# A change to a kernel

A Trainium2 kernel in Tile. Each change is traced through the code before it is run; then its result is given, and at the end why.

## The inputs

From the reference program:

~~~python
D_MODEL = 1024
BATCH = 1
SEQ = 2048
DEPTH = 2
DEC_BATCH = 8
DEC_SEQ = 4
PAST_LEN = 4096
PAGE_SIZE = 128
N_A_LAYERS = DEPTH // 2
N_B_LAYERS = DEPTH - N_A_LAYERS
EXPAND = 2
BRANCH_WIDTH = EXPAND * D_MODEL
A_HEADS = 4
A_KEY_WIDTH = D_MODEL // 2
A_HEAD_DK = A_KEY_WIDTH // A_HEADS
A_HEAD_DV = BRANCH_WIDTH // A_HEADS
A_GATE_RANK = 16
A_GATE_NORMALIZER = 16.0
A_CHUNK = 64
A_IN_WIDTH = 2 * A_KEY_WIDTH + 2 * BRANCH_WIDTH + A_GATE_RANK
B_HEAD_DIM = 64
B_HEADS = BRANCH_WIDTH // B_HEAD_DIM
B_KV_HEADS = 4
B_GROUP = B_HEADS // B_KV_HEADS
B_KV_WIDTH = B_KV_HEADS * B_HEAD_DIM
B_IN_WIDTH = 2 * BRANCH_WIDTH
WINDOW = 128
SWA_BLOCK = 128
ROPE_THETA = 10000.0
RMS_EPS = 1e-6
kernel_name = 'yoco_gla_swa_sink_decoder_step'
_drawn_inputs = setup_inputs
def setup_inputs(seed: int = 0) -> dict:
    key = jax.random.key(seed)
    ks = jax.random.split(key, 24)
    def nrm(k, shape, scale):
        return jax.random.normal(k, shape, jnp.float32) * scale
    win_buf = min(WINDOW, PAST_LEN)
    return {
        'x_prompt': nrm(ks[0], (BATCH, SEQ, D_MODEL), 1.0),
        'x_sample': nrm(ks[1], (DEC_BATCH, DEC_SEQ, D_MODEL), 1.0),
        'state_gla': nrm(ks[2], (N_A_LAYERS, DEC_BATCH, A_HEADS, A_HEAD_DK, A_HEAD_DV), 0.5),
        'cache_swa_k': nrm(ks[3], (DEC_BATCH, win_buf, B_KV_HEADS, B_HEAD_DIM), 1.0),
        'cache_swa_v': nrm(ks[4], (DEC_BATCH, win_buf, B_KV_HEADS, B_HEAD_DIM), 1.0),
        'a_norm': 1.0 + nrm(ks[5], (N_A_LAYERS, D_MODEL), 0.02),
        'a_w_in': nrm(ks[6], (N_A_LAYERS, D_MODEL, A_IN_WIDTH), D_MODEL ** -0.5),
        'a_w_gate2': nrm(ks[7], (N_A_LAYERS, A_GATE_RANK, A_KEY_WIDTH), A_GATE_RANK ** -0.5),
        'a_b_gate': nrm(ks[8], (N_A_LAYERS, A_KEY_WIDTH), 0.1),
        'a_out_norm': 1.0 + nrm(ks[9], (N_A_LAYERS, A_HEAD_DV), 0.02),
        'a_w_out': nrm(ks[10], (N_A_LAYERS, BRANCH_WIDTH, D_MODEL), BRANCH_WIDTH ** -0.5),
        'kv_norm': 1.0 + nrm(ks[11], (D_MODEL,), 0.02),
        'w_k': nrm(ks[12], (D_MODEL, B_KV_WIDTH), D_MODEL ** -0.5),
        'w_v': nrm(ks[13], (D_MODEL, B_KV_WIDTH), D_MODEL ** -0.5),
        'k_norm': 1.0 + nrm(ks[14], (B_HEAD_DIM,), 0.02),
        'b_norm': 1.0 + nrm(ks[15], (N_B_LAYERS, D_MODEL), 0.02),
        'b_w_in': nrm(ks[16], (N_B_LAYERS, D_MODEL, B_IN_WIDTH), D_MODEL ** -0.5),
        'b_q_norm': 1.0 + nrm(ks[17], (N_B_LAYERS, B_HEAD_DIM), 0.02),
        'b_sinks': nrm(ks[18], (N_B_LAYERS, B_HEADS), 0.5),
        'b_w_out': nrm(ks[19], (N_B_LAYERS, BRANCH_WIDTH, D_MODEL), BRANCH_WIDTH ** -0.5),
    }
def setup_inputs(seed=0):
    import zlib
    import numpy as np
    out = dict(_drawn_inputs(seed))
    spreads = {}
    factors = {'a_out_norm': 5.524,
     'kv_norm': 2.755,
     'k_norm': 2.936,
     'b_norm': 8.0,
     'b_q_norm': 8.0,
     'b_sinks': 58.857}
    for name, (base, spread) in spreads.items():
        noise = np.random.default_rng([zlib.crc32(name.encode()), seed]).standard_normal(out[name].shape)
        drawn = base * np.exp(spread * noise) if base else spread * noise
        out[name] = __import__('jax').numpy.asarray(drawn.astype(out[name].dtype))
    for name, factor in factors.items():
        out[name] = (out[name] * factor).astype(out[name].dtype)
    return out
~~~

## The kernel

This version passes the check below. Parts that the changes do not touch are left out, as marked.

~~~python
from contextlib import ExitStack
import numpy as np
import concourse.bass as bass
import concourse.tile as tile
from concourse import mybir
from concourse.masks import make_identity
F32 = mybir.dt.float32
F16 = mybir.dt.float16
BF16 = mybir.dt.bfloat16
U8 = mybir.dt.uint8
AF = mybir.ActivationFunctionType
ALU = mybir.AluOpType
# ... lines 13 to 15 left out
P = 128
D = 1024
SEQ = 2048
NCH = SEQ // P
NBL = 4
KT = D // P
AH, DK, DV = 4, 128, 512
RANK = 16
HD = 64
NKV = 4
GRP = 8
NS, TS = 8, 4
SMP = NS * TS
# ... lines 29 to 33 left out
SU = 1024.0
SW = 1024.0
DESC = 1.0 / (SU * SW)
# ... lines 37 to 41 left out
VB = 8.0
PSH = 55.0
NW = 12
NG = 2
# ... lines 46 to 48 left out
def build(tc, i, o):
    nc = tc.nc
    ctx = ExitStack()
    with ctx:
# ... lines 53 to 55 left out
        dr = ctx.enter_context(tc.tile_pool(name="dr", bufs=1, space=DRAM))
        _body(tc, nc, cp, sb, ps, dr, i, o)
def _body(tc, nc, cp, sb, ps, dr, i, o):
# ... lines 59 to 62 left out
    def T(tag, shape, dt, bufs=None):
        return sb.tile(shape, dt, tag=tag, name=nm(tag), **({} if bufs is None else {"bufs": bufs}))
    def PT(tag, shape, dt=F32, bufs=1):
# ... lines 66 to 72 stand in the diff
    idf = C("idf", [P, P], F32)
# ... lines 74 to 87 stand in the diff
    dve.memset(rms, 1.0)
    dve.memset(rms.rearrange("p (b t) -> p b t", t=TS)[:, :, 0:1], 0.0)
    one_b = C("one_b", [P, 1], F32)
    dve.memset(one_b, 1.0)
    def gain_tile(tag, src, n, sc):
        t = C(tag, [P, n], F32)
        nc.scalar.dma_start(t, src.rearrange("(k p) -> p k", p=P))
        g = C(tag + "s", [P, n], F32)
# ... lines 96 to 151 left out
    kvS = C("kvS", [SMP, 2, NKV, HD], F32)
    hsd = dr.tile([SMP, D], F32, tag="hsd", name="hsd")
    rtd = dr.tile([P, NCH, 4, HD], F32, tag="rtd", name="rtd")
    ogd = [dr.tile([P, 16, 2, P], F16, tag=f"ogd{c}", name=f"ogd{c}") for c in range(NCH)]
    ogd2 = [dr.tile([P, 16, 2, P], F16, tag=f"oge{c}", name=f"oge{c}") for c in range(NCH)]
    hd = [dr.tile([P, D], F32, tag=f"hd{c}", name=f"hd{c}") for c in range(NCH)]
    def weave(main, fill):
        main, fill = list(main), list(fill)
        done = 0
        for n, f in enumerate(main):
            f()
            upto = len(fill) * (n + 1) // len(main)
            for g in fill[done:upto]:
                g()
            done = upto
        for g in fill[done:]:
            g()
    def rsqrt(ss, n, a, b, k=1):
        m = T("rs_m", [P, 8], F32, 4)
        r = T("rs_r", [P, 8], F32, 6)
# ... lines 172 to 185 stand in the diff
            self.parts, self.gs, self.kts = parts, gs, list(kts)
        def steps(self):
            return [lambda half=half: self.load(half) for half in range(2)]
        def load(self, half):
            ncol, gs = self.ncol, self.gs
            if self.t is None:
# ... lines 192 to 198 stand in the diff
                    src[half * nk * P : (half + 1) * nk * P].rearrange("(k p) c -> p k c", p=P),
                )
            for n in range(nk):
# ... lines 202 to 208 stand in the diff
    class Cols:
        def __init__(self, w, c0, ncol, gs, ng):
            self.per = 1024 // ncol
            self.units = []
            for u in range(w.shape[0] // P // self.per):
                k0 = u * self.per
                self.units.append(Unit([(0, ncol, w[k0 * P : (k0 + self.per) * P, c0 : c0 + ncol])], ncol, gs, [(k0 + n) % ng for n in range(self.per)]))
        def steps(self):
            return [f for u in self.units for f in u.steps()]
# ... lines 218 to 222 left out
    def proj_steps(out, lhs, rhs, nk, per=4):
        todo = [(k, n, a, b) for k in range(nk) for n, (a, b) in enumerate(PASSES)]
        box = []
        def step(part):
            if not box:
                box.append(out())
            for k, n, a, b in part:
                mm(box[0], lhs(k, a), rhs(k, b), start=k == 0 and n == 0, stop=k == nk - 1 and n == 2)
        return [lambda part=todo[x : x + per]: step(part) for x in range(0, len(todo), per)], box
    def norm_T(xh, n, dst):
        junk = T("og", [P, 512], BF16, 1)
        ss = T("ss", [P, 3], F32, 4)
        for half in range(2):
            act(junk[:n], xh[half], AF.Square, accum_out=ss[:n, half : half + 1])
        dve.tensor_tensor(ss[:n, 2:3], ss[:n, 0:1], ss[:n, 1:2], ALU.add)
        r = rsqrt(ss[:n, 2:3], n, 1.0 / D / SU / SU, EPS / SU / SU)
        for half in range(2):
            x = xh[half]
# ... lines 241 to 247 stand in the diff
    wg_raw = T("E", [P, KT, RANK], F32, 2)
    nc.sync.dma_start(wg_raw, i["a_w_in"][0, :, 5120:5136].rearrange("(k p) c -> p k c", p=P))
# ... lines 250 to 259 stand in the diff
        for k in range(KT):
            mm(pg[p0 : p0 + 2 * RANK, :n], wg[:, k, :], u[:, k, 0, :], start=k == 0, stop=False)
            mm(pg[p0 : p0 + RANK, :n], wg[:, k, :RANK], u[:, k, 1, :], start=False, stop=k == KT - 1)
        act(dst, pg[p0 : p0 + 2 * RANK, :n], AF.Copy, scale=DESC)
    def logs(g, w, h, n, mask, bt):
        pz = PT("tr", [P, 512], bufs=2)
        mm(pz[:, :n], w[:, h * P : (h + 1) * P], g, start=True, stop=True)
# ... lines 267 to 298 left out
        w.qk = [
            Unit([(0, P, w_in[u * 512 : u * 512 + 512, h * P : (h + 1) * P]), (P, P, w_in[u * 512 : u * 512 + 512, 512 + h * P : 512 + (h + 1) * P])], 256, gs_a, range(u * 4, u * 4 + 4))
            for u in range(2)
        ]
# ... lines 303 to 307 left out
    class Blk:
# ... lines 309 to 314 left out
                st, box = proj_steps(lambda: PT("pj", [P, 512], bufs=2), w, lambda k, b: uT[self.j][:, k, b, :], KT)
# ... lines 316 to 329 left out
                st, box = proj_steps(lambda: PT("pj", [P, 512], bufs=2), lambda k, a: uT[self.j][:, k, a, c * P : (c + 1) * P], w, KT)
# ... lines 331 to 342 left out
        def level_steps(self):
            def diag():
                S = self.S = T("S", [P, 512], F32, 1)
# ... lines 346 to 356 left out
            def level(li, m):
                bt, S, qT, kT = self.bt, self.S, self.q, self.k
# ... lines 359 to 361 left out
                E = T("E", [P, 512], F32, 2)
# ... lines 363 to 375 left out
                X = T("X", [P, 2, 512], F16, 2)
# ... lines 377 to 393 left out
        def decay_steps(self):
            def qe_():
# ... lines 396 to 400 left out
                qe = self.qe = T("qe", [P, 2, 512], F16, NG)
                split((qe[:, 0], qe[:, 1]), E0)
            def ke_():
                E1 = T("E", [P, 512], F32, 2)
                bc = self.bt.rearrange("p (c t) -> p c t", t=P)
                dve.tensor_tensor(E1.rearrange("p (c t) -> p c t", t=P), bc[:, :, P - 1 : P].to_broadcast([P, 4, P]), bc, ALU.subtract)
                act(E1, E1, AF.Exp, scale=1.0 / 16)
# ... lines 408 to 414 stand in the diff
                Sh = self.Sh = T("Sh", [P, 2, 512], F16, NG)
                split((Sh[:, 0], Sh[:, 1]), self.S, SST / (SQ * SQ))
            return [qe_, ke_, sh_]
        def chunk_steps(self, c):
            s = slice(c * P, (c + 1) * P)
            h, j = self.h, self.j
            first = j == 0 and c == 0
            last = j == NBL - 1 and c == 3
            box = {}
            def kv():
                v = self.v[c]
                pkv = PT("kv", [P, 512])
# ... lines 427 to 454 left out
            def norm():
                po = box["po"]
                og = box["og"] = T("og", [P, 512], F32, 1)
                ss = T("ss", [P, 3], F32, 4)
                act(og, po, AF.Square, accum_out=ss[:, 0:1])
                k2 = (2.0 / (DESC * SOG)) ** 2
                r = rsqrt(ss[:, 0:1], P, k2 / DV, k2 * EPS * OA * OA * DK)
                dve.scalar_tensor_tensor(og, po, r[:, 0:1], self.sg[c], ALU.mult, ALU.mult)
            return [kv, out, upd, norm, lambda: spill_og(box["og"], ogd[j * 4 + c], h)]
    state = [None]
# ... lines 465 to 471 stand in the diff
        nc.sync.dma_start(dst[:, h * 4 : (h + 1) * 4], ot)
    def sproj_steps(tiles, nk, act_hi_lo):
        box = []
        def one(x, w):
            if not box:
                box.append(PT("pj", [P, 512], bufs=2)[:, : len(tiles) * SMP].rearrange("p (x t) -> p x t", t=SMP))
# ... lines 478 to 483 left out
    class SampleA:
        def __init__(self, h, w):
            self.h, self.w = h, w
        def proj_steps(self):
            w = self.w
            st, box = sproj_steps([w.q, w.k] + w.v.cols(4) + w.g.cols(4), KT, lambda: uTs)
            def fin():
                pp = box[0]
                self.qkv = T("sqk", [P, 6, SMP], F32, 1)
                act(self.qkv, pp[:, :6], AF.Copy, scale=DESC * SQ)
                sg = self.sg = T("ssg", [P, 4, SMP], F32, 1)
                act(sg, pp[:, 6:], AF.Tanh, scale=0.5 * DESC)
                dve.scalar_tensor_tensor(sg, sg, 1.0, pp[:, 6:], ALU.add, ALU.mult)
            return st + [fin]
        def steps(self):
# ... lines 499 to 502 left out
            bx = {}
# ... lines 504 to 506 left out
            def diag():
# ... lines 508 to 512 left out
                S = bx["S"] = T("S", [96, SMP], F32, 1)
# ... lines 514 to 519 left out
            def level(li, m):
                bt, S = bx["bt"], bx["S"]
# ... lines 522 to 525 left out
                E = T("E", [P, SMP], F32, 2)
# ... lines 527 to 532 left out
                X = dup3(T("X", [P, 2, 3, SMP], F16, 2), E)
# ... lines 534 to 538 left out
            def mid():
                bt, S = bx["bt"], bx["S"]
                qs, ks = self.qkv[:, 0, :], self.qkv[:, 1, :]
                Sh = bx["Sh"] = T("Sh", [96, SMP], F16, NG)
# ... lines 543 to 554 left out
            def stack():
                bt = bx["bt"]
                ks = self.qkv[:, 1, :]
                E1 = T("E", [P, SMP], F32, 2)
                E3 = T("E", [P, 3, SMP], F32, 2)
                dve.tensor_tensor(b3(E1), b3(bt)[:, :, TS - 1 : TS].to_broadcast([P, NS, TS]), b3(bt), ALU.subtract)
                act(E1, E1, AF.Exp, scale=1.0 / 16)
                s3 = [P, 3, SMP]
                dve.tensor_tensor(E3, E1.unsqueeze(1).to_broadcast(s3), ks.unsqueeze(1).to_broadcast(s3), ALU.mult)
                vd = T("X", [P, 4, 3, SMP], F32, 2)
                act(vd, self.qkv[:, 2:].unsqueeze(2).to_broadcast([P, 4, 3, SMP]), AF.Copy)
# ... lines 566 to 574 stand in the diff
                vst = bx["vst"] = T("ke", [96, 512], F16, NG)
                act(vst, pv_, AF.Copy)
                dve.tensor_tensor(vst[64:96], pv_[64:96], vst[64:96], ALU.subtract)
                bx["po"] = PT("o", [SMP, 512], bufs=2)
                mm(bx["po"], bx["Sh"], vst, start=True, stop=False)
            def seq(b):
                sr = T("og", [P, 512], F32, 1)
# ... lines 582 to 587 left out
                dve.tensor_scalar(km, bx["kst"], bm[:, b : b + 1], None, ALU.mult)
                pkv = PT("kv", [P, 512])
# ... lines 590 to 594 left out
            def fin():
                po = bx["po"]
                ob = T("og", [SMP, 512], F32, 1)
                ss = T("ss", [P, 3], F32, 4)
                act(ob, po, AF.Square, accum_out=ss[:SMP, 0:1])
                k2 = (2.0 / (DESC * SOG)) ** 2
                r = rsqrt(ss[:SMP, 0:1], SMP, k2 / DV, k2 * EPS * OA * OA * DK)
# ... lines 602 to 608 stand in the diff
            return [diag, lambda: level(0, 2), lambda: level(1, 1), mid, stack] + [lambda b=b: seq(b) for b in range(NS)] + [fin]
    hw = {0: head_weights(0)}
    for f in u_steps(0):
        f()
    for u in hw[0].qk:
        for f in u.steps():
            f()
    for f in hw[0].v.steps() + hw[0].g.steps():
# ... lines 617 to 673 left out
    def out_steps(wo, half, ogs, finish, c):
        ot = []
        def load():
            for q in range(4):
                t = T(("sg", "v")[c % 2], [P, 4, 2, P], F16, 4)
                nc.sync.dma_start(t, ogs[c][:, q * 4 : q * 4 + 4])
                ot.append(t)
        st, box = proj_steps(lambda: PT("pj", [P, 512], bufs=2), lambda k, a: ot[k // 4][:, k % 4, a, :], wo, 16)
        return [load] + st + [lambda: finish(half, c, box[0])]
    def out_sample(wo, half, finish_s):
        st, box = sproj_steps(wo.cols(4), 16, lambda: ogTs[0])
        def fin():
            t = T("ssg", [P, 4, SMP], F32, 1)
# ... lines 687 to 693 stand in the diff
        cs = slice(half * 512, half * 512 + 512)
        rows = slice(c * P, (c + 1) * P)
# ... lines 696 to 719 left out
    def run(steps):
        for f in steps:
            f()
    wo = out_w(i["a_w_out"][0], 0, gs_o)
    run(wo.steps())
    weave(prev_tail, [f for c in range(3) for f in out_steps(wo, 0, ogd, a_finish, c)])
    rope_tables()
    wo1 = out_w(i["a_w_out"][0], 1, gs_o)
    for c in range(3, NCH):
        run(out_steps(wo, 0, ogd, a_finish, c))
        if c == 12:
            run(wo1.steps())
    run(out_sample(wo, 0, a_finish_s))
    def rope_mul(eng, t1, t2, src, ct, st):
        H2 = HD // 2
        sh = list(src.shape)
        hs = [sh[0], sh[1], H2]
        eng.tensor_tensor(t1, src, ct.unsqueeze(1).to_broadcast(sh), ALU.mult)
# ... lines 738 to 748 stand in the diff
        def __init__(self, g):
            self.kvu = Unit([(0, HD, i["w_k"][:, g * HD : (g + 1) * HD]), (HD, HD, i["w_v"][:, g * HD : (g + 1) * HD])], P, gs_kv, range(KT))
            self.kv = lambda kt, hl, s=ALL: self.kvu(kt, hl, s)
            self.q = Cols(i["b_w_in"][0], g * 512, 512, gs_b, KT)
            self.g = Cols(i["b_w_in"][0], BW + g * 512, 512, gs_b, KT)
        def steps(self):
            return self.q.steps() + self.kvu.steps() + self.g.steps()
    class BBlk:
        def __init__(self, g, c, w, prev):
            self.g, self.c, self.w = g, c, w
            self.prev = prev if c > 0 else None
        def steps(self):
            g, c, w = self.g, self.c, self.w
# ... lines 762 to 773 stand in the diff
                sq = T("E", [P, 512], F32, 2)
                act(sq, qs, AF.Square)
                dve.tensor_reduce(ss, h3(sq), AX.X, ALU.add)
                r = rsqrt(ss, P, 1.0 / HD, EPS, 8)
                qn = T("qT", [P, 512], F32, 1)
                dve.tensor_tensor(h3(qn), h3(qs), r.unsqueeze(2).to_broadcast([P, 8, HD]), ALU.mult)
                q1 = self.q1 = T("kT", [P, 512], F32, 1)
                q2 = T("S", [P, 512], F32, 1)
# ... lines 782 to 787 stand in the diff
                act(jk[:, :HD], pkv[:, :HD], AF.Square, accum_out=ssk[:, 0:1])
                V = Vt[c % 4]
                split((V[:, 0, :HD], V[:, 1, :HD]), pkv[:, HD:], DESC * VB)
                r = rsqrt(ssk[:, 0:1], P, 1.0 / HD, EPS / DESC / DESC)
                kn = T("kn", [P, HD], F32, 2)
                dve.tensor_scalar(kn, pkv[:, :HD], r[:, 0:1], None, ALU.mult)
# ... lines 794 to 798 left out
                if c == NCH - 1:
                    nc.sync.dma_start(o["ckp"][0, :, g, :], t1)
                    vf = T("kn", [P, HD], F32, 2)
                    act(vf, pkv[:, HD:], AF.Copy, scale=DESC)
                    nc.sync.dma_start(o["cvp"][0, :, g, :], vf)
                KK = KKt[c % 2]
                split((KK[:, 0, :HD], KK[:, 0, HD:]), t1)
                pool.tensor_copy(KK[:, 1, :HD], KK[:, 0, :HD])
                self.KK, self.V = KK, V
# ... lines 808 to 815 stand in the diff
            def gate():
                sg = self.sg = T("sg", [P, 512], F32, 4)
                act(sg, gb[0], AF.Tanh, scale=0.5 * DESC)
                dve.scalar_tensor_tensor(sg, sg, 1.0, gb[0], ALU.add, ALU.mult)
            def q_split():
                q1 = h3(self.q1)
# ... lines 822 to 836 stand in the diff
            def maxima(hp):
                if hp == 0:
                    bx["mx"] = T("mx", [P, GRP], F32, 2)
                kvs = self.kvs
                pm = PT("lev", [P, 2, 256])
                lo = (2 - len(kvs)) * P
                for z in range(2):
                    h = hp * 2 + z
                    for n, (Kb, _) in enumerate(kvs):
                        n2 = n + 2 - len(kvs)
                        mm(pm[:, z, n2 * P : (n2 + 1) * P], self.Q1[:, h, :], Kb[:, 0], start=True, stop=True)
                for z in range(2):
                    h = hp * 2 + z
                    jk = T("jk2", [P, 256], BF16, 1)
                    hh = g * GRP + h
                    dve.tensor_tensor_reduce(
                        jk[:, lo:], pm[:, z, lo:], madd.rearrange("p a b -> p (a b)")[:, lo:], 1.0, sink8[:, hh : hh + 1], ALU.add, ALU.max, bx["mx"][:, h : h + 1]
                    )
            def shift():
                nm_ = self.QL[:, :, HD]
                dve.tensor_scalar(nm_, bx["mx"], -1.0, PSH, ALU.mult, ALU.add)
                es = bx["es"] = T("es", [P, GRP], F32, 2)
                dve.tensor_tensor(es, sink8[:, g * GRP : (g + 1) * GRP], nm_, ALU.add)
# ... lines 860 to 866 stand in the diff
                kvs = self.kvs
                if n >= len(kvs):
                    return
                Kb = kvs[n][0]
                pst = PT("o", [P, 4, P], bufs=2)
                hs = slice(hh * 4, hh * 4 + 4)
                mm(pst, Kb[:, 0], self.Q1[:, hs, :], start=True, stop=False)
                mm(pst, Kb[: HD + 1, 1], bx["Q2"][: HD + 1, hs, :], start=False, stop=True)
                pe = T("st", [P, 4, P], F32, 2)
                dve.tensor_tensor(pe, pst, mT[:, n + 2 - len(kvs), :].unsqueeze(1).to_broadcast([P, 4, P]), ALU.add)
                act(pe, pe, AF.Exp, scale=0.125)
                ph = T("v", [P, 2, 4, P], F16, 4)
                split((ph[:, 0], ph[:, 1]), pe)
                bx[hh, n] = ph
            def values(hh):
                kvs = self.kvs
                if hh == 0:
                    bx["og"] = T("og", [P, 512], F32, 1)
                    bx["rv"] = T("rv", [P, GRP], F32, 2)
                og, rv, es = bx["og"], bx["rv"], bx["es"]
                po = PT("kv", [P, 4, HD + 1])
                nn = len(kvs) * 3
                for h in range(4):
                    x = 0
                    for n, (_, Vb) in enumerate(kvs):
                        for a, b in PASSES:
                            mm(po[:, h, :], bx[hh, n][:, a, h, :], Vb[:, b, :], start=x == 0, stop=x == nn - 1)
                            x += 1
                d = T("dn", [P, 4], F32, 2)
                rs = slice(hh * 4, hh * 4 + 4)
                dve.scalar_tensor_tensor(d, po[:, :, HD], 2.0**20, es[:, rs], ALU.mult, ALU.add)
                dve.reciprocal(rv[:, rs], d)
# ... lines 899 to 908 stand in the diff
        def proj_steps(self):
            w = self.w
            st, box = sproj_steps([w.kv] + w.q.cols(4) + w.g.cols(4), KT, lambda: uTs)
            def fin():
                pp = box[0]
                qk = self.qk = T("sqk", [P, 5, SMP], F32, 1)
                act(qk, pp[:, :5], AF.Copy)
                sg = self.sg = T("ssg", [P, 4, SMP], F32, 1)
                act(sg, pp[:, 5:], AF.Tanh, scale=0.5 * DESC)
                dve.scalar_tensor_tensor(sg, sg, 1.0, pp[:, 5:], ALU.add, ALU.mult)
            return st + [fin]
        def steps(self):
            g, N = self.g, SMP
            bx = {}
            e = lambda t: t.unsqueeze(1)
            smo = ogTs
            def norm():
                if g == 0:
# ... lines 927 to 978 stand in the diff
                kc = T("st", [P, NS, HD], F32, 2)
                nc.sync.dma_start(kc, i["cache_swa_k"][:, :, g, :].rearrange("b j d -> j b d"))
                vc = T("st", [P, NS, HD], F32, 2)
                nc.sync.dma_start(vc, i["cache_swa_v"][:, :, g, :].rearrange("b j d -> j b d"))
                KC = T("ke", [P, NS, 2, HD], F16, NG)
                split((KC[:, :, 0], KC[:, :, 1]), kc)
                VC = bx["VC"] = T("ke", [P, NS, 2, HD], F16, NG)
# ... lines 986 to 993 stand in the diff
                f2 = lambda t: t.rearrange("p b r t -> p (b r t)")
                Q1, Q2, Kc, Kn, VC, Vn = (bx[x] for x in ("Q1", "Q2", "Kc", "Kn", "VC", "Vn"))
                pS = PT("o", [P, 160], bufs=2)
                for b4 in range(4):
                    b = tq * 4 + b4
                    out = pS[b4 * 32 : b4 * 32 + 32, :P]
                    mm(out, fl(Q1[:, b]), Kc[:, b, :], start=True, stop=False)
                    mm(out, fl(Q2[:, b]), Kc[:HD, b, :], start=False, stop=True)
# ... lines 1002 to 1008 stand in the diff
                dve.tensor_scalar(mx[:, 1:2], mx[:, 0:1], -0.125, None, ALU.mult)
                act(sm, sm, AF.Exp, scale=0.125, bias=mx[:, 1:2], accum_out=mx[:, 2:3])
                act(mx[:, 3:4], sk, AF.Exp, scale=0.125, bias=mx[:, 1:2])
# ... lines 1012 to 1020 stand in the diff
                split((Pc[:SMP, 1, 0], Pc[:SMP, 1, 1]), r4(pP[:SMP, 1, :]))
                pO = PT("kv", [P, GRP // 2, 4, TS])
                for b4 in range(4):
                    b = tq * 4 + b4
                    for pr in range(2):
                        out = pO[pr * HD : (pr + 1) * HD, :, b4, :]
                        rr = lambda t: t.rearrange("p (x z) t -> p z x t", z=2)[:, pr]
                        for n, (a, z) in enumerate(PASSES):
                            mm(out, VC[:, b, z, :], rr(Pc[:, 0, a, b4]), start=n == 0, stop=False)
                        for n, (a, z) in enumerate(PASSES):
                            mm(out, Vn[:, z, :], rr(Pc[:SMP, 1, a, b4]), start=False, stop=n == 2)
                of = T("skn2", [P, GRP // 2, 16], F32, 1)
# ... lines 1033 to 1065 stand in the diff
        cs = slice(half * 512, half * 512 + 512)
        hr = T("E", [P, 512], F32, 2)
        nc.sync.dma_start(hr, hd[c][:, cs])
# ... lines 1069 to 1071 left out
    def b_finish_s(half, pt):
        cs = slice(half * 512, half * 512 + 512)
        hr = T("E", [SMP, 512], F32, 2)
        nc.sync.dma_start(hr, hsd[:, cs])
# ... lines 1076 to 1082 stand in the diff
    wo1 = out_w(i["b_w_out"][0], 1, None)
    for c in range(3, NCH):
        run(out_steps(wo, 0, ogd2, b_finish, c))
        if c == 10:
            run(wo1.steps())
    run(out_sample(wo, 0, b_finish_s))
    for c in range(NCH):
# ... lines 1090 to 1112 left out
    for tq in range(2):
# ... lines 1114 to 1148 left out
def kernel(**inputs):
# ... lines 1150 to 1155 left out
    feed.update(consts())
    for name, a in feed.items():
        arrays[f"in_{name}_dram"] = a
# ... lines 1159 to 1165 stand in the diff
~~~

## The check

Each version is built for the chip and then run in the instruction-level simulator with its race detector on. The run must end, and the outputs must be finite and agree with the reference within bounds. A version can fail by a data race, a semaphore race, a deadlock, NaN or inf, wrong values, a read of memory that it has not written, or a refusal by the build. The simulator fills memory that was never written with NaN and refuses most reads of bytes that still belong to an earlier tile. Tile gives a tile its slot at its first write; tiles of one tag take their slots in the order in which the code first writes them, while other ready work may be reordered; a deadlock over slots is found when the kernel is built.

## Change 1, to the kernel above

~~~diff
--- before.py
+++ after.py
@@ -66,7 +66,16 @@
         return ps.tile(shape, dt, tag=tag, name=nm(tag), bufs=bufs)
     def C(tag, shape, dt):
         return cp.tile(shape, dt, tag=tag, name=tag)
-    mm = nc.tensor.matmul
+    pin = [False, None]
+    def order(x):
+        if pin[0] and pin[1] is not None:
+            tc.add_manual_dep(x.ins, pin[1].name, mybir.DependencyInfo(mybir.DependencyClass.NoSync, mybir.DependencyReason.DATA), reason="order")
+        pin[1] = x.ins
+        return x
+    def mm(*a, **k):
+        return order(nc.tensor.matmul(*a, **k))
+    def tp(*a):
+        return order(nc.tensor.transpose(*a))
     act = nc.scalar.activation
     dve = nc.vector
     pool = nc.gpsimd
@@ -74,14 +83,14 @@
     make_identity(nc, idf)
     idh = C("idh", [P, P], F16)
     make_identity(nc, idh)
-    lvm = C("lvm", [P, 7, 256], U8)
+    lvm = T("lvm", [P, 7, 256], U8, 1)
     for li in range(7):
         f = T("st", [P, 64], F32, 2)
         nc.scalar.dma_start(f, i["c_lvl"][:, li])
         dve.tensor_copy(lvm[:, li].rearrange("p (c t) -> p c t", t=64), f.unsqueeze(1).to_broadcast([P, 4, 64]))
     mhalf = C("mhalf", [P, 16], F32)
     pool.memset(mhalf, -0.5)
-    rmask = C("rmask", [P, 512], BF16)
+    rmask = T("rmask", [P, 512], BF16, 1)
     dve.memset(rmask, 1.0)
     dve.memset(rmask.rearrange("p (c t) -> p c t", t=P)[:, :, 0:1], 0.0)
     rms = C("rms", [P, SMP], F32)
@@ -172,14 +181,15 @@
         pool.tensor_scalar(m[:n, :k], ss, a, b, ALU.mult, ALU.add)
         pool.tensor_tensor(r[:n, :k], m[:n, :k], mhalf[:n, :k], ALU.pow)
         return r
-    def split(dst, src, sc=None):
+    def split(dst, src, sc=None, eng=dve):
         hi, lo = dst
         if sc is None:
             act(hi, src, AF.Copy)
-            dve.tensor_tensor(lo, src, hi, ALU.subtract)
+            eng.tensor_tensor(lo, src, hi, ALU.subtract)
         else:
             act(hi, src, AF.Copy, scale=sc)
             dve.scalar_tensor_tensor(lo, src, sc, hi, ALU.mult, ALU.subtract)
+    weng = [dve]
     class Unit:
         def __init__(self, parts, ncol, gs, kts):
             self.ncol, self.t = ncol, None
@@ -192,7 +202,7 @@
                 self.t = T("W", [P, 2, 1024], F16, NW)
             wt = self.t
             nk = 512 // ncol
-            raw = T("wraw", [P, 512], F32, 2)
+            raw = T("wraw", [P, 512], F32, 3)
             for off, w, src in self.parts:
                 nc.sync.dma_start(
                     raw.rearrange("p (k c) -> p k c", c=ncol)[:, :, off : off + w],
@@ -202,7 +212,11 @@
                 s = slice(n * ncol, (n + 1) * ncol)
                 d = slice(half * 512 + n * ncol, half * 512 + (n + 1) * ncol)
                 g = SW if gs is None else gs[:, self.kts[half * nk + n] : self.kts[half * nk + n] + 1]
-                split((wt[:, 0, d], wt[:, 1, d]), raw[:, s], g)
+                if weng[0] is pool:
+                    pool.tensor_scalar(raw[:, s], raw[:, s], g, None, ALU.mult)
+                    split((wt[:, 0, d], wt[:, 1, d]), raw[:, s], eng=pool)
+                else:
+                    split((wt[:, 0, d], wt[:, 1, d]), raw[:, s], g)
         def __call__(self, k, hl, s):
             return self.t.rearrange("p z (k c) -> p z k c", c=self.ncol)[:, hl, k, s]
     ALL = slice(0, None)
@@ -241,7 +255,7 @@
             dve.tensor_scalar(x, x, r[:n, 0:1], None, ALU.mult)
             pt = PT("tr", [P, 4, P], bufs=2)
             for k in range(4):
-                nc.tensor.transpose(pt[:, k, :n], x[:, k * P : (k + 1) * P], idf[:n, :n])
+                tp(pt[:, k, :n], x[:, k * P : (k + 1) * P], idf[:n, :n])
             split((dst(half * 4, 0), dst(half * 4, 1)), pt[:, :, :n])
     uT = [T("uT", [P, KT, 2, 512], F16, 4) for _ in range(NBL)]
     uTs = C("uTs", [P, KT, 2, SMP], F16)
@@ -250,10 +264,10 @@
     wg = C("wg", [P, KT, 2 * RANK], F16)
     for k in range(KT):
         split((wg[:, k, :RANK], wg[:, k, RANK:]), wg_raw[:, k, :], gs_a[:, k : k + 1])
-    w2 = C("w2", [P, 512], F32)
+    w2 = T("w2", [P, 512], F32, 1)
     for n in range(8):
         nc.scalar.dma_start(w2[n * RANK : (n + 1) * RANK], i["a_w_gate2"][0])
-    gl = C("gl", [P, 512], F32)
+    gl = T("gl", [P, 512], F32, 1)
     gls = C("gls", [2 * RANK, SMP], F32)
     def glow(u, n, dst, p0):
         pg = PT("tr", [P, 512], bufs=2)
@@ -408,7 +422,7 @@
                 dve.tensor_tensor(E1, E1, self.k, ALU.mult)
                 pk = PT("tr", [P, 512], bufs=2)
                 for c in range(4):
-                    nc.tensor.transpose(pk[:, c * P : (c + 1) * P], E1[:, c * P : (c + 1) * P], idf)
+                    tp(pk[:, c * P : (c + 1) * P], E1[:, c * P : (c + 1) * P], idf)
                 ke = self.ke = T("ke", [P, 2, 512], F16, NG)
                 split((ke[:, 0], ke[:, 1]), pk)
             def sh_():
@@ -465,7 +479,7 @@
     def spill_og(og, dst, h):
         pt = PT("tr", [P, 512], bufs=2)
         for k in range(4):
-            nc.tensor.transpose(pt[:, k * P : (k + 1) * P], og[:, k * P : (k + 1) * P], idf)
+            tp(pt[:, k * P : (k + 1) * P], og[:, k * P : (k + 1) * P], idf)
         ot = T("ogT", [P, 4, 2, P], F16, 2)
         pv = pt.rearrange("p (k t) -> p k t", t=P)
         split((ot[:, :, 0, :], ot[:, :, 1, :]), pv)
@@ -566,9 +580,9 @@
                 pk = PT("tr", [96, P], bufs=2)
                 pv_ = PT("tr", [96, 512], bufs=2)
                 z3 = lambda t: t.rearrange("p z t -> p (z t)")
-                nc.tensor.transpose(pk, z3(E3), idf)
+                tp(pk, z3(E3), idf)
                 for x in range(4):
-                    nc.tensor.transpose(pv_[:, x * P : (x + 1) * P], z3(vd[:, x]), idf)
+                    tp(pv_[:, x * P : (x + 1) * P], z3(vd[:, x]), idf)
                 kst = bx["kst"] = T("kst", [96, P], F16, 1)
                 act(kst, pk, AF.Copy)
                 dve.tensor_tensor(kst[32:64], pk[32:64], kst[32:64], ALU.subtract)
@@ -602,7 +616,7 @@
                 dve.tensor_scalar(ob, po, r[:SMP, 0:1], None, ALU.mult)
                 pt = PT("tr", [P, 4, SMP], bufs=2)
                 for x in range(4):
-                    nc.tensor.transpose(pt[:, x, :], ob[:, x * P : (x + 1) * P], idf[:SMP, :SMP])
+                    tp(pt[:, x, :], ob[:, x * P : (x + 1) * P], idf[:SMP, :SMP])
                 sg = self.sg
                 dve.tensor_tensor(sg, pt, sg, ALU.mult)
                 split((ogTs[0][:, h * 4 : h * 4 + 4, 0, :], ogTs[0][:, h * 4 : h * 4 + 4, 1, :]), sg)
@@ -687,7 +701,7 @@
             act(t, box[0], AF.Copy, scale=OSC)
             pt = PT("tr", [SMP, 512], bufs=2)
             for x in range(4):
-                nc.tensor.transpose(pt[:, x * P : (x + 1) * P], t[:, x, :], idf)
+                tp(pt[:, x * P : (x + 1) * P], t[:, x, :], idf)
             finish_s(half, pt)
         return st + [fin]
     def a_finish(half, c, pp):
@@ -738,11 +752,15 @@
         eng.tensor_tensor(t2[:, :, :H2], src[:, :, H2:], st[:, :H2].unsqueeze(1).to_broadcast(hs), ALU.mult)
         eng.tensor_tensor(t2[:, :, H2:], src[:, :, :H2], st[:, H2:].unsqueeze(1).to_broadcast(hs), ALU.mult)
     h3 = lambda t: t.rearrange("p (h d) -> p h d", d=HD)
-    Vt = [C(f"V{n}", [P, 2, HD + 1], F16) for n in range(4)]
+    Vall = T("rmask", [P, 4, 2, HD + 1], F16, 1)
+    Vt = [Vall[:, n] for n in range(4)]
     for t in Vt:
         pool.memset(t[:, 0, HD:], 1.0)
         pool.memset(t[:, 1, HD:], 0.0)
-    KKt = [C(f"KK{n}", [P, 2, P], F16) for n in range(2)]
+    KKall = T("lvm", [P, 2, 2, P], F16, 1)
+    KKt = [KKall[:, n] for n in range(2)]
+    Kall = T("gl", [P, 4, 2, P], F16, 1)
+    QLall = T("w2", [P, 2, GRP, HD + 1], F16, 1)
     for t in KKt:
         pool.memset(t[:, 1, HD:], 1.0)
     class GroupW:
@@ -762,12 +780,10 @@
             u = uT[c // 4]
             ts = slice((c % 4) * P, (c % 4 + 1) * P)
             lhs = lambda k, a: u[:, k, a, ts]
-            qst, qb = proj_steps(lambda: PT("pj", [P, 512], bufs=2), lhs, w.q, KT)
-            kst, kb = proj_steps(lambda: PT("tr", [P, P], bufs=2), lhs, w.kv, KT, 12)
-            gst, gb = proj_steps(lambda: PT("pj", [P, 512], bufs=2), lhs, w.g, KT)
+            qst, qb = proj_steps(lambda: PT("pj", [P, 512], bufs=2), lhs, w.q, KT, 2)
+            kst, kb = proj_steps(lambda: PT("tr", [P, P], bufs=2), lhs, w.kv, KT, 8)
+            gst, gb = proj_steps(lambda: PT("pj", [P, 512], bufs=2), lhs, w.g, KT, 2)
             def q_norm():
-                self.rt = T("bt", [P, 4, HD], F32, 2)
-                nc.sync.dma_start(self.rt, rtd[:, c])
                 ss = T("ss9", [P, 8], F32, 2)
                 qs = T("E", [P, 512], F32, 2)
                 act(qs, qb[0], AF.Copy, scale=DESC)
@@ -782,6 +798,8 @@
                 rope_mul(pool, h3(q1), h3(q2), h3(qn), self.rt[:, 0, :], self.rt[:, 1, :])
                 dve.tensor_tensor(q1, q1, q2, ALU.add)
             def k_norm():
+                self.rt = T("bt", [P, 4, HD], F32, 2)
+                nc.sync.dma_start(self.rt, rtd[:, c])
                 pkv = kb[0]
                 ssk = T("ss", [P, 3], F32, 4)
                 jk = T("jk2", [P, 256], BF16, 1)
@@ -808,8 +826,8 @@
             def k_T():
                 pK = PT("tr", [P, 2, P], F16, bufs=2)
                 for n in range(2):
-                    nc.tensor.transpose(pK[:, n], self.KK[:, n], idh)
-                K = self.K = T("K", [P, 2, P], F16, 4)
+                    tp(pK[:, n], self.KK[:, n], idh)
+                K = self.K = Kall[:, c % 4]
                 dve.tensor_copy(K, pK)
                 self.kv = (K, self.V)
                 self.kvs = ([self.prev.kv] if self.prev else []) + [self.kv]
@@ -822,15 +840,22 @@
                 Qh = self.Qh = T("qe", [P, GRP, 2, HD], F16, NG)
                 act(Qh[:, :, 0, :], q1, AF.Copy)
                 dve.tensor_copy(Qh[:, :, 1, :], Qh[:, :, 0, :])
-                QL = self.QL = T("QL", [P, GRP, HD + 1], F16, 2)
+                QL = self.QL = QLall[:, c % 2]
                 dve.tensor_tensor(QL[:, :, :HD], q1, Qh[:, :, 0, :], ALU.subtract)
             def q_T():
                 pQ = PT("tr", [P, GRP, P], F16, bufs=2)
                 for h in range(GRP):
-                    nc.tensor.transpose(pQ[:, h, :], self.Qh[:, h, :, :], idh)
+                    tp(pQ[:, h, :], self.Qh[:, h, :, :], idh)
                 Q1 = self.Q1 = T("X", [P, GRP, P], F16, 2)
                 act(Q1, pQ, AF.Copy)
-            return qst + [q_norm] + kst + [k_norm] + gst[:3] + [k_T, q_split] + gst[3:] + [gate, q_T]
+            def both(f, *gs):
+                def x():
+                    f()
+                    for g_ in gs:
+                        g_()
+                return x
+            self.heads = [k_T, q_T]
+            return kst[:-1] + [both(kst[-1], k_norm)] + qst[:-1] + [both(qst[-1], q_norm)] + gst[:9] + [both(gst[9], q_split)] + gst[10:-1] + [both(gst[-1], gate)]
         def attend_steps(self):
             g = self.g
             bx = {}
@@ -860,7 +885,7 @@
                 act(es, es, AF.Exp, scale=0.125, bias=lnb[:, 0:1])
                 pL = PT("tr", [P, GRP, P], F16, bufs=2)
                 for h in range(GRP):
-                    nc.tensor.transpose(pL[: HD + 1, h, :], self.QL[:, h, :], idh)
+                    tp(pL[: HD + 1, h, :], self.QL[:, h, :], idh)
                 Q2 = bx["Q2"] = T("sth", [P, GRP, P], F16, 2)
                 dve.tensor_copy(Q2[: HD + 1], pL[: HD + 1])
             def scores(hh, n):
@@ -899,10 +924,10 @@
                 sv = h3(self.sg)[:, rs, :]
                 pool.tensor_tensor(sv, sv, rv[:, rs].unsqueeze(2).to_broadcast([P, 4, HD]), ALU.mult)
                 dve.tensor_tensor(h3(og)[:, rs, :], po[:, :, :HD], sv, ALU.mult)
-            out = [lambda hp=hp: maxima(hp) for hp in range(GRP // 2)] + [shift]
-            for hh in range(2):
-                out += [lambda hh=hh, n=n: scores(hh, n) for n in range(2)] + [lambda hh=hh: values(hh)]
-            return out + [lambda: spill_og(bx["og"], ogd2[self.c], g)]
+            first = self.heads + [lambda hp=hp: maxima(hp) for hp in range(GRP // 2)] + [shift]
+            second = [lambda hh=hh, n=n: scores(hh, n) for hh in range(2) for n in range(2)]
+            second += [lambda hh=hh: values(hh) for hh in range(2)]
+            return first, second + [lambda: spill_og(bx["og"], ogd2[self.c], g)]
     class SampleB:
         def __init__(self, g, w):
             self.g, self.w = g, w
@@ -927,52 +952,59 @@
                     ogTs[0] = T("ogTs", [P, 16, 2, SMP], F16, 1)
                 qk = self.qk
                 pkv = PT("tr", [N, P], bufs=2)
-                nc.tensor.transpose(pkv, qk[:, 0, :], idf)
+                tp(pkv, qk[:, 0, :], idf)
                 pq = PT("tr", [N, 512], bufs=2)
                 for x in range(4):
-                    nc.tensor.transpose(pq[:, x * P : (x + 1) * P], qk[:, 1 + x, :], idf)
+                    tp(pq[:, x * P : (x + 1) * P], qk[:, 1 + x, :], idf)
+                kv = T("skv", [N, P], F32, 1)
+                act(kv, pkv, AF.Copy)
+                qr = T("v", [N, 512], F32, 4)
+                act(qr, pq, AF.Copy)
                 ss = T("ss9s", [P, 8], F32, 2)
                 ssk = T("ss", [P, 3], F32, 4)
                 sq = T("v", [N, 512], F32, 4)
-                act(sq, pq, AF.Square)
+                act(sq, qr, AF.Square)
                 dve.tensor_reduce(ss[:N], h3(sq), AX.X, ALU.add)
                 jk = T("jk2", [P, 256], BF16, 1)
-                act(jk[:N, :HD], pkv[:, :HD], AF.Square, accum_out=ssk[:N, 0:1])
+                act(jk[:N, :HD], kv[:, :HD], AF.Square, accum_out=ssk[:N, 0:1])
                 r = rsqrt(ss[:N], N, 1.0 / HD, EPS / DESC / DESC, 8)
                 rk = rsqrt(ssk[:N, 0:1], N, 1.0 / HD, EPS / DESC / DESC)
                 kn = T("skn", [N, HD], F32, 2)
-                dve.tensor_scalar(kn, pkv[:, :HD], rk[:N, 0:1], None, ALU.mult)
+                dve.tensor_scalar(kn, kv[:, :HD], rk[:N, 0:1], None, ALU.mult)
                 t2 = T("skn", [N, HD], F32, 2)
                 kr = kvS[:, 0, g, :]
                 rope_mul(dve, e(kr), e(t2), e(kn), rts[:, 2, :], rts[:, 3, :])
                 dve.tensor_tensor(kr, kr, t2, ALU.add)
-                act(kvS[:, 1, g, :], pkv[:, HD:], AF.Copy, scale=DESC)
+                act(kvS[:, 1, g, :], kv[:, HD:], AF.Copy, scale=DESC)
                 Vn = bx["Vn"] = T("sV", [N, 2, HD], F16, 1)
-                split((Vn[:, 0], Vn[:, 1]), pkv[:, HD:], DESC * VB)
-                KK = T("sKK", [N, 2, HD], F16, 1)
+                split((Vn[:, 0], Vn[:, 1]), kv[:, HD:], DESC * VB)
+                KK = bx["KK"] = T("sKK", [N, 2, HD], F16, 1)
                 split((KK[:, 0], KK[:, 1]), kr)
                 qn = T("v", [N, 512], F32, 4)
-                dve.tensor_tensor(h3(qn), h3(pq), r[:N].unsqueeze(2).to_broadcast([N, 8, HD]), ALU.mult)
-                pK = PT("tr", [P, N], F16, bufs=2)
-                nc.tensor.transpose(pK, KK.rearrange("p a d -> p (a d)"), idh[:N, :N])
-                Kn = bx["Kn"] = T("sK", [P, N], F16, 1)
-                dve.tensor_copy(Kn, pK)
+                dve.tensor_tensor(h3(qn), h3(qr), r[:N].unsqueeze(2).to_broadcast([N, 8, HD]), ALU.mult)
                 q1 = T("v", [N, 512], F32, 4)
                 q2 = T("v", [N, 512], F32, 4)
                 rope_mul(dve, h3(q1), h3(q2), h3(qn), rts[:, 0, :], rts[:, 1, :])
                 dve.tensor_tensor(q1, q1, q2, ALU.add)
-                Qh = T("v", [N, GRP, 2, HD], F16, 4)
+                Qh = bx["Qh"] = T("ke", [N, GRP, 2, HD], F16, NG)
                 act(Qh[:, :, 0, :], h3(q1), AF.Copy)
                 dve.tensor_copy(Qh[:, :, 1, :], Qh[:, :, 0, :])
-                QL = T("sth", [N, GRP, HD], F16, 2)
+                QL = bx["QLs"] = T("Sh", [N, GRP, HD], F16, NG)
                 dve.tensor_tensor(QL, h3(q1), Qh[:, :, 0, :], ALU.subtract)
+            def norm_2():
+                Qh, QL, KK = bx["Qh"], bx["QLs"], bx["KK"]
+                pK = PT("tr", [P, N], F16, bufs=2)
+                tp(pK, KK.rearrange("p a d -> p (a d)"), idh[:N, :N])
+                Kn = bx["Kn"] = T("sK", [P, N], F16, 1)
+                dve.tensor_copy(Kn, pK)
                 pQ = PT("tr", [P, GRP, N], F16, bufs=2)
+                for h in range(GRP):
+                    tp(pQ[:, h, :], Qh[:, h, :, :], idh[:N, :N])
+                Q1 = bx["Q1"] = T("sq1", [P, NS, GRP, TS], F16, 1)
+                act(Q1, pQ.rearrange("p r (b t) -> p b r t", t=TS), AF.Copy)
                 pL = PT("tr", [HD, GRP, N], F16, bufs=2)
                 for h in range(GRP):
-                    nc.tensor.transpose(pQ[:, h, :], Qh[:, h, :, :], idh[:N, :N])
-                    nc.tensor.transpose(pL[:, h, :], QL[:, h, :], idh[:N, :N])
-                Q1 = bx["Q1"] = T("sq1", [P, NS, GRP, TS], F16, 1)
-                act(Q1, pQ.rearrange("p r (b t) -> p b r t", t=TS), AF.Copy)
+                    tp(pL[:, h, :], QL[:, h, :], idh[:N, :N])
                 Q2 = bx["Q2"] = T("sq2", [HD, NS, GRP, TS], F16, 1)
                 dve.tensor_copy(Q2, pL.rearrange("p r (b t) -> p b r t", t=TS))
             def cache():
@@ -986,8 +1018,8 @@
                 split((VC[:, :, 0], VC[:, :, 1]), vc, VB)
                 pKc = PT("tr", [P, NS, P], F16, bufs=2)
                 for b in range(NS):
-                    nc.tensor.transpose(pKc[:, b, :], KC[:, b].rearrange("p a d -> p (a d)"), idh)
-                Kc = bx["Kc"] = T("sth", [P, NS, P], F16, 2)
+                    tp(pKc[:, b, :], KC[:, b].rearrange("p a d -> p (a d)"), idh)
+                Kc = bx["Kc"] = T("Sh", [P, NS, P], F16, NG)
                 act(Kc, pKc, AF.Copy)
             def att(tq):
                 fl = lambda t: t.rearrange("p r t -> p (r t)")
@@ -1002,7 +1034,7 @@
                 bs = slice(tq * 4, tq * 4 + 4)
                 mm(pS[:, P:], f2(Q1[:, bs]), Kn, start=True, stop=False)
                 mm(pS[:, P:], f2(Q2[:, bs]), Kn[:HD], start=False, stop=True)
-                sm = T("og", [P, 160], F32, 1)
+                sm = bx["sm"] = T("ssm", [P, 160], F32, 1)
                 mx = T("mxs", [P, 4], F32, 2)
                 sk = sinkr[:, g : g + 1]
                 dve.tensor_tensor_reduce(sm, pS, smask[:, tq, :], 1.0, sk, ALU.add, ALU.max, mx[:, 0:1])
@@ -1012,9 +1044,11 @@
                 dve.tensor_tensor(mx[:, 2:3], mx[:, 2:3], mx[:, 3:4], ALU.add)
                 dve.reciprocal(mx[:, 2:3], mx[:, 2:3])
                 dve.tensor_scalar(sm, sm, mx[:, 2:3], None, ALU.mult)
+            def att_2(tq):
+                sm, VC, Vn = bx["sm"], bx["VC"], bx["Vn"]
                 pP = PT("tr", [P, 2, P], bufs=2)
-                nc.tensor.transpose(pP[:, 0, :], sm[:, :P], idf)
-                nc.tensor.transpose(pP[:SMP, 1, :], sm[:, P:], idf)
+                tp(pP[:, 0, :], sm[:, :P], idf)
+                tp(pP[:SMP, 1, :], sm[:, P:], idf)
                 Pc = T("ogT", [P, 2, 2, 4, GRP, TS], F16, 2)
                 r4 = lambda t: t.rearrange("p (b r t) -> p b r t", r=GRP, t=TS)
                 split((Pc[:, 0, 0], Pc[:, 0, 1]), r4(pP[:, 0, :]))
@@ -1033,33 +1067,55 @@
                 tk = slice(tq * 16, tq * 16 + 16)
                 dve.scalar_tensor_tensor(of, pO.rearrange("p x b t -> p x (b t)"), 2.0**-20, self.sg[:, :, tk], ALU.mult, ALU.mult)
                 split((smo[0][:, g * 4 : g * 4 + 4, 0, tk], smo[0][:, g * 4 : g * 4 + 4, 1, tk]), of)
-            return [norm, cache] + [lambda tq=tq: att(tq) for tq in range(2)]
+            return [norm, norm_2, cache] + [lambda tq=tq, f=f: f(tq) for tq in range(2) for f in (att, att_2)]
     gw = {0: GroupW(0)}
     for c in range(NCH):
         run(out_steps(wo1, 1, ogd, a_finish, c))
         if c == 10:
             run(gw[0].steps())
     run(out_sample(wo1, 1, a_finish_s))
-    tail = []
-    prev = None
-    for g in range(NKV):
-        for c in range(NCH):
-            blk = BBlk(g, c, gw[g], prev)
-            if tail:
-                weave(blk.steps(), tail)
-            else:
-                run(blk.steps())
-            tail = blk.attend_steps()
-            prev = blk
-            if c == 12 and g + 1 < NKV:
+    pin[0] = True
+    weng[0] = pool
+    ORDER = "BfAffBffffBfAfffBBAfffffAfBfAfffAffffBAfff"
+    blks = []
+    parts = {}
+    boundary = []
+    for t in range(-2, NKV * NCH):
+        fill = []
+        n = t + 2
+        if n < NKV * NCH:
+            g, c = divmod(n, NCH)
+            blk = BBlk(g, c, gw[g], blks[-1] if c else None)
+            blks.append(blk)
+            fill = blk.steps()
+            parts[n] = blk.attend_steps()
+            if c == 8:
+                sm = SampleB(g, gw[g])
+                fill += sm.proj_steps()
+                boundary += sm.steps()
+        lists = {
+            "A": list(parts[t + 1][0]) if t + 1 in parts else [],
+            "B": list(parts.pop(t)[1]) if t in parts else [],
+        }
+        nf = ORDER.count("f")
+        seen = done = 0
+        for x in ORDER:
+            if x == "f":
+                seen += 1
+                upto = len(fill) * seen // nf
+                run(fill[done:upto])
+                done = upto
+            elif lists[x]:
+                lists[x].pop(0)()
+        if n < NKV * NCH and c == 12:
+            if g + 1 < NKV:
                 gw[g + 1] = GroupW(g + 1)
                 run(gw[g + 1].steps())
-            if c == 12 and g == NKV - 1:
+            else:
                 wo = out_w(i["b_w_out"][0], 0, None)
                 run(wo.steps())
-        sm = SampleB(g, gw[g])
-        run(sm.proj_steps())
-        tail += sm.steps()
+        if boundary:
+            boundary.pop(0)()
     for n, (od, ca) in enumerate((("cks", "cache_swa_k"), ("cvs", "cache_swa_v"))):
         nc.sync.dma_start(o[od][:, : WIN - TS], i[ca][:, TS:])
     def b_finish(half, c, pp):
@@ -1076,7 +1132,8 @@
         y = T("st", [SMP, 512], F32, 2)
         dve.tensor_tensor(y, pt, hr, ALU.add)
         nc.sync.dma_start(o["ys"].flatten_outer_dims()[:, cs], y)
-    weave(tail, [f for c in range(3) for f in out_steps(wo, 0, ogd2, b_finish, c)])
+    pin[0] = False
+    run([f for c in range(3) for f in out_steps(wo, 0, ogd2, b_finish, c)])
     for n, od in enumerate(("cks", "cvs")):
         for b in range(NS):
             nc.sync.dma_start(o[od][b, WIN - TS :], kvS[b * TS : (b + 1) * TS, n])
@@ -1159,7 +1216,7 @@
         i[name] = nc.dram_tensor(f"in_{name}_dram", a.shape, mybir.dt.from_np(a.dtype), kind="ExternalInput").ap()
     for name, shape in _OUTS:
         o[name] = nc.dram_tensor(f"out_{name}_dram", shape, F32, kind="ExternalOutput").ap()
-    with tile.TileContext(nc) as tc:
+    with tile.TileContext(nc, schedule_with_timeline_sim=True) as tc:
         build(tc, i, o)
     r = _run(nc, [arrays], core_ids=[0])
     return tuple(r.results[0][f"out_{name}_dram"] for name, _ in _OUTS)
~~~

### Trace

1. Hunks in order.
- `order`, `mm`, `tp`: a NoSync edge from each TensorE instruction to the previous one while `pin[0]` is set.
- `lvm`, `rmask`: from constants to one-slot tags.
- `split` gains `eng`; `weng` selects GpSimd for weight splitting; `wraw` goes from 2 to 3 slots.
- `w2`, `gl`: one-slot tags. Transposes go through `tp`.
- `Vall`, `KKall`, `Kall`, `QLall` take tags `rmask`, `lvm`, `gl`, `w2`.
- `BBlk`: steps reordered, `rt` load moved, `heads` deferred; `attend_steps` returns two lists.
- `SampleB`: `norm`/`norm_2` and `att`/`att_2`; new tags `skv`, `ssm`; `ke`, `Sh` reused.
- Main loop: three-stage pipeline under `ORDER`; the tail is no longer woven; timeline scheduling is switched on.

2. Does the manual edge form a cycle? `order(x)` is called once `x` exists, and names `pin[1]`, an earlier instruction. The chain is then program order on TensorE, which agrees with the order of first writes within each PSUM tag. `pin[0] = False` ends it before `b_finish` work. The builder's handling of the edge is not visible in the kernel; the call has the documented argument form.

3. One-slot reuse: can an old tile be read after the new one's first write? The `Vall` memsets and `KKall` memsets stand after the layer-A heads and after `weave(prev_tail, ...)`. Printed readers of `gl`/`w2`/`rmask` are in the layer-A gate path; the exact calls are left out. Nothing printed after `rope_mul` reads any of the old names, so release does not depend on later work.
 Sizes: `Vall` 4*2*65*2 = 1040 B against 1024; `KKall` 1024 against 1792; `Kall` 2048 against 2048; `QLall` 2080 against 2048. A slot takes the maximum. Removed: V 1040, KK 1024, K 2048, QL 2080 B. Added: `wraw` 2048, `ssm` 640, `skv` 512 B and the small excesses. Space shrinks.

4. Are all bytes of the new arrays written before reads? `Vt` gets column `HD` from the two memsets, and `split((V[:, 0, :HD], V[:, 1, :HD]), ...)` fills the rest. `KK[:, 1, HD:]` is memset, the other three quarters are written in `k_norm`. `K` is wholly written by `dve.tensor_copy(K, pK)`. `QL[:, :, :HD]` comes from `q_split`, and `nm_ = self.QL[:, :, HD]` is written in `shift` before the transposes there. Every read is covered.

5. Index rings under the pipeline. Block n is projected at t=n-2, its heads run at t=n-1, its scores and values at t=n; block n+1 also reads K and V of n at t=n+1.
 - V[n%4] is rewritten at t=n+2, after that read.
 - K[n%4] is rewritten by `k_T` of n+4 at t=n+3.
 - KK[n%2] is read at t=n-1, rewritten at t=n.
 - QL[n%2] is read in `shift` at t=n-1, rewritten at t=n.
 Program order is right for each, and Tile orders the accesses.

6. Does `ORDER` run every step? It holds seven B, seven A and 28 f. `first` has 2 + 4 + 1 = 7, `second` has 4 + 2 + 1 = 7. Fill is 3 + 12 + 12 = 27. At t=-2 both lists are empty; at t=-1 only A exists; at t=0 both; at t=63 only B runs. `self.heads` is set by `blk.steps()`, called before `blk.attend_steps()`. `self.prev.kv` is set by the previous iteration's `k_T`. Nothing is dropped.

7. PSUM tag `tr`, two slots: can an open `kst` group starve a transpose? First f gives 27//28 = 0 steps, then A runs `k_T`, then two f run kst 0 and 1, a B runs `scores`, and the next f runs the last kst with `k_norm`. No other `tr` tile opens in between. At c=8 the fill is longer, so kst 0 may precede `k_T`; then `pkv` and `pK` occupy the two slots, and `pQ` comes only after `k_norm` has been emitted. No cycle follows. `pj`: q, g, then the sample projection open one after another, each closed by its reader. `kv`, `lev` and `o` tiles open and close within one step. These tags still total the same banks.

8. SBUF tags across stages. `qe` (2): `q_T` of t+1 is the second A, after 8 f; `q_split` of t+2 is fill index 24, so it comes later. `X` (2): n in use while n+1 is written; `sth` (2): n is last read in `scores`, before `shift` writes n+1. `es` (2) likewise. `sg` (4): t, t+1, t+2 are live. `v` (4): four `ph` tiles live until `values`, all inside one iteration; the sample's `v` tiles are in a boundary step between iterations. There `qr`, `sq`, `qn`, `q1`, `q2` make five, but `q2` comes after `qr`'s and `sq`'s last reads. `bt` (2): `rt` is loaded in `k_norm`, and the list now places `k_norm` before `q_norm`, so the moved load still precedes both readers.

9. Sample lifetimes. Projection is in the c=8 fill; seven boundary steps are popped at c=8 to 14. `ke`: `Qh` dies in `norm_2`, KC takes the other slot, VC takes `Qh`'s slot. `Sh`: `QLs` then `Kc`. `ssm` (1) is written in `att`, read in `att_2` of the same tq before the next. `sqk` and `ssg` are finished before the next group's c=8. Does `att_2` miss a local name? It fetches `sm, VC, Vn`; `tq` is its parameter, `smo`, `g`, `SMP` are enclosing. All are bound.

10. Weight slots: group g+1 needs 4+1+4 = 9 `W` units while the old nine live, against NW = 12. Could that block? New loads are emitted after c=12 and wait for c=13..15 matmuls, which need only the old weights. In pinned TensorE order those matmuls precede the first use of the new weights, so old slots are released first. The waiting loads depend on nothing that the old matmuls need, and other ready work may be scheduled around them. No cycle.

11. GpSimd weight path: `pool.tensor_scalar(raw, raw, g, ...)` uses SBUF only; `split(..., eng=pool)` copies on ScalarE, then subtracts SBUF operands. The Trainium skill says GpSimd has no PSUM access; no PSUM operand occurs here. Same-partition elements stay on the same core, so consecutive instructions do not exchange partitions. The arithmetic differs at most by one fp32 rounding. `gw[0]` still uses VectorE, being emitted before `weng[0] = pool`.

12. Weighing: no certain fault was found. The riskiest new access is the rings of K and QL in the one-slot tags, closed for K by `K = self.K = Kall[:, c % 4]` with its last read at t=n+1 and rewrite at t=n+3. The residual risk is a slot deadlock from pinning plus timeline scheduling. The forecast is a pass.

Verdict before the run: it passes the check (chance of passing: 77 in 100).

### Result

The version passed the check.

## Why change 1 passed

A near version was refused by the build:

~~~text
ValueError: I-20161: Engine Pool is invalid for TensorScalarPtr instruction. Must be DVE. A scalar_tensor_tensor runs only on the Vector engine (DVE), and the compiler refuses the program. Use nc.vector.scalar_tensor_tensor
  line 732, in run: f()
  line 198, in <lambda>: return [lambda half=half: self.load(half) for half in range(2)]
  line 215, in load: split((wt[:, 0, d], wt[:, 1, d]), raw[:, s], g, weng[0])
  line 191, in split: eng.scalar_tensor_tensor(lo, src, sc, hi, ALU.mult, ALU.subtract)
~~~

From that version to this one:

~~~diff
--- before.py
+++ after.py
@@ -189,5 +189,5 @@
         else:
             act(hi, src, AF.Copy, scale=sc)
-            eng.scalar_tensor_tensor(lo, src, sc, hi, ALU.mult, ALU.subtract)
+            dve.scalar_tensor_tensor(lo, src, sc, hi, ALU.mult, ALU.subtract)
     weng = [dve]
     class Unit:
@@ -213,5 +213,9 @@
                 d = slice(half * 512 + n * ncol, half * 512 + (n + 1) * ncol)
                 g = SW if gs is None else gs[:, self.kts[half * nk + n] : self.kts[half * nk + n] + 1]
-                split((wt[:, 0, d], wt[:, 1, d]), raw[:, s], g, weng[0])
+                if weng[0] is pool:
+                    pool.tensor_scalar(raw[:, s], raw[:, s], g, None, ALU.mult)
+                    split((wt[:, 0, d], wt[:, 1, d]), raw[:, s], eng=pool)
+                else:
+                    split((wt[:, 0, d], wt[:, 1, d]), raw[:, s], g)
         def __call__(self, k, hl, s):
             return self.t.rearrange("p z (k c) -> p z k c", c=self.ncol)[:, hl, k, s]
~~~

The riskiest point for the build is the weight split moved to GpSimd. With `weng[0]` set to `pool`, `load` first runs `pool.tensor_scalar(raw[:, s], raw[:, s], g, None, ALU.mult)`, which scales `raw` in place. It then calls `split(..., eng=pool)` without a scale, so `split` takes its `sc is None` branch: the copy runs on ScalarE and `eng.tensor_tensor(lo, src, hi, ALU.subtract)` on GpSimd, with all operands in SBUF.

The near version passed `g` and `weng[0]` together. That took the other branch, where `eng.scalar_tensor_tensor(lo, src, sc, hi, ALU.mult, ALU.subtract)` ran on Pool, and the build refused it. The deciding rule comes from the message: `scalar_tensor_tensor` runs only on the Vector engine. The passing version keeps that line as `dve.scalar_tensor_tensor` and routes GpSimd around it.

Both GpSimd forms that remain stand in `rsqrt` already, as `pool.tensor_scalar` and `pool.tensor_tensor`. The pass also shows the builder accepting `tensor_scalar` on Pool with the `gs` column as scalar.

The ring inside `Kall` holds: `Kall[:, c % 4]` is last read at t=n+1 and rewritten at t=n+3. No chip run is shown.

The trace in hindsight. The forecast was right. Step 11 covers the deciding place but closes it mainly on PSUM access. It sees that `split(..., eng=pool)` subtracts SBUF operands, yet does not say that dropping the scale avoids a DVE-only `scalar_tensor_tensor`.

Step 10 is false where it says "New loads are emitted after c=12 and wait for c=13..15 matmuls": NW = 12 less the nine old units leaves three slots, so three of the nine new units need no old slot. Its conclusion of no cycle stands.

The other counts check: seven A, seven B, 28 f, 27 fill steps, 6192 B removed.

Step 3 rested partly on left-out layer-A calls, and step 2 left the builder's handling of the edge open. For this program the pass settles that edge and the slot deadlock doubted in step 12.

To carry over. When work moves to GpSimd through an engine parameter, follow the argument into each branch of the helper and check that every instruction reached there is allowed on that engine; `scalar_tensor_tensor` is refused on Pool.
